# A change to a kernel

A Trainium2 kernel in raw Bass. Each change is traced through the code before it is run; then its result is given, and at the end why.

## The inputs

From the reference program:

~~~python
D_MODEL = 1024
BATCH = 1
SEQ = 512
DEPTH = 1
DEC_BATCH = 8
DEC_SEQ = 4
PAST_LEN = 4096
PAGE_SIZE = 128
N_META = 16
MIX_WIDTH = D_MODEL
GDN_WIDTH = MIX_WIDTH // 2
CONF_WIDTH = MIX_WIDTH - GDN_WIDTH
GDN_HEAD_DIM = 128
GDN_HEADS = GDN_WIDTH // GDN_HEAD_DIM
GDN_CONV = 4
GDN_CHUNK = 64
QKV_WIDTH = 3 * GDN_WIDTH
CONF_CONV = 31
IN_WIDTH = QKV_WIDTH + GDN_WIDTH + 2 * GDN_HEADS + 2 * CONF_WIDTH
N_KEYS = 128
N_EXPERTS = N_KEYS * N_KEYS
PEER_HEADS = 8
PEER_KEY_DIM = 128
PEER_TOPK = 16
PEER_BLOCK = 128
DT_MIN = 0.001
DT_MAX = 0.1
EPS = 1e-6
kernel_name = 'gdn_conformer_peer_hybrid_step'
_drawn_inputs = setup_inputs
def setup_inputs(seed: int = 0) -> dict:
    key = jax.random.key(seed)
    ks = jax.random.split(key, 24)
    f32 = jnp.float32
    def nrm(k, shape, scale):
        return scale * jax.random.normal(k, shape, f32)
    dt = jnp.exp(jax.random.uniform(ks[7], (DEPTH, GDN_HEADS), f32, math.log(DT_MIN), math.log(DT_MAX)))
    return {
        'x_prompt': nrm(ks[0], (BATCH, SEQ, D_MODEL), 1.0),
        'x_sample': nrm(ks[1], (DEC_BATCH, DEC_SEQ, D_MODEL), 1.0),
        'state_gdn': nrm(ks[2], (DEPTH, DEC_BATCH, GDN_HEADS, GDN_HEAD_DIM, GDN_HEAD_DIM), 0.05),
        'state_qkv_conv': nrm(ks[3], (DEPTH, DEC_BATCH, GDN_CONV - 1, QKV_WIDTH), 1.0),
        'state_conf_conv': nrm(ks[4], (DEPTH, DEC_BATCH, CONF_CONV - 1, CONF_WIDTH), 1.0),
        'meta_tokens': nrm(ks[5], (N_META, D_MODEL), 1.0),
        'norm_mix_w': 1.0 + nrm(ks[6], (DEPTH, D_MODEL), 0.02),
        'w_in': nrm(ks[8], (DEPTH, D_MODEL, IN_WIDTH), D_MODEL ** -0.5),
        'conv_qkv_w': nrm(ks[9], (DEPTH, GDN_CONV, QKV_WIDTH), GDN_CONV ** -0.5),
        'a_log': jnp.log(jax.random.uniform(ks[10], (DEPTH, GDN_HEADS), f32, 1.0, 16.0)),
        'dt_bias': dt + jnp.log(-jnp.expm1(-dt)),
        'gdn_norm_w': 1.0 + nrm(ks[11], (DEPTH, GDN_HEAD_DIM), 0.02),
        'conf_dw_w': nrm(ks[12], (DEPTH, CONF_CONV, CONF_WIDTH), CONF_CONV ** -0.5),
        'conf_dw_b': nrm(ks[13], (DEPTH, CONF_WIDTH), 0.02),
        'conf_ln_w': 1.0 + nrm(ks[14], (DEPTH, CONF_WIDTH), 0.02),
        'conf_ln_b': nrm(ks[15], (DEPTH, CONF_WIDTH), 0.02),
        'w_out': nrm(ks[16], (DEPTH, MIX_WIDTH, D_MODEL), MIX_WIDTH ** -0.5),
        'norm_ffn_w': 1.0 + nrm(ks[17], (DEPTH, D_MODEL), 0.02),
        'w_query': nrm(ks[18], (DEPTH, D_MODEL, PEER_HEADS * 2 * PEER_KEY_DIM), D_MODEL ** -0.5),
        'sub_keys': nrm(ks[19], (DEPTH, PEER_HEADS, 2, N_KEYS, PEER_KEY_DIM), PEER_KEY_DIM ** -0.5),
        'expert_u': nrm(ks[20], (DEPTH, N_EXPERTS, D_MODEL), D_MODEL ** -0.5),
        'expert_v': nrm(ks[21], (DEPTH, N_EXPERTS, D_MODEL), PEER_HEADS ** -0.5),
        'final_norm_w': 1.0 + nrm(ks[22], (D_MODEL,), 0.02),
    }
def setup_inputs(seed=0):
    import zlib
    import numpy as np
    out = dict(_drawn_inputs(seed))
    spreads = {}
    factors = {'gdn_norm_w': 36.311,
     'conf_ln_w': 29.482,
     'conf_ln_b': 30.477,
     'final_norm_w': 22.467,
     'norm_ffn_w': 16.386}
    for name, (base, spread) in spreads.items():
        noise = np.random.default_rng([zlib.crc32(name.encode()), seed]).standard_normal(out[name].shape)
        drawn = base * np.exp(spread * noise) if base else spread * noise
        out[name] = jnp.asarray(drawn.astype(out[name].dtype))
    for name, factor in factors.items():
        out[name] = (out[name] * factor).astype(out[name].dtype)
    return out
~~~

## The kernel

This version passes the check below. Parts that the changes do not touch are left out, as marked.

~~~python
from contextlib import ExitStack
import numpy as np
import concourse.bass as bass
from concourse import mybir
F32 = mybir.dt.float32
F32R = mybir.dt.float32r
U32 = mybir.dt.uint32
BF16 = mybir.dt.bfloat16
ALU = mybir.AluOpType
ACT = mybir.ActivationFunctionType
AX = mybir.AxisListType
P = 128
D = 1024
KT = D // P
META, SEQ, NSEQ, STEPS = 16, 512, 8, 4
TP = META + SEQ
TS = NSEQ * STEPS
NT = TP + TS
TB = 112
NTB = NT // TB
HALF = NT // 2
HEADS, DH = 4, 128
QC, CC = 4, 31
QKV, GW, CW = 1536, 512, 512
NQ, NG = QKV // P, CW // P
INW = QKV + GW + 2 * HEADS + 2 * CW
QEXT = (QC - 1) + TP
QSEG = (QC - 1) + STEPS
CEXT = (CC - 1) + TP
CSEG = (CC - 1) + STEPS
# ... lines 31 to 36 left out
CHUNKS = [(0, 128), (128, 128), (256, 128), (384, 128), (512, 16), (TP, TS)]
# ... lines 38 to 82 left out
class Steps:
    def __init__(self, sem, counts):
        self.sem, self.counts, self.n = sem, counts, 0
    def op(self, ins, *name):
        ins.then_inc(self.sem, 1)
        self.n += 1
        if name:
            self.counts[name] = self.n
        return ins
    def now(self, eng):
        if self.n:
            eng.wait_ge(self.sem, self.n)
    def wait(self, eng, *name):
        eng.wait_ge(self.sem, self.counts.get(name, 1))
def linear_blocks():
    z0, ab0 = QKV, QKV + GW
    v0 = ab0 + 2 * HEADS
    blocks = [("ab", 0, [("in", ab0, P)])]
    blocks += [("qkv", i, [("in", WB * i, WB)]) for i in range(QKV // WB)]
    glu = [("glu", c, [("in", v0 + P * c, P), ("in", v0 + CW + P * c, P)]) for c in range(NG)]
    z = [("z", i, [("in", z0 + WB * i, WB)]) for i in range(GW // WB)]
    blocks[1:1] = [glu[0]]
    blocks += [glu[1], z[0], z[1], glu[3], glu[2]]
    blocks += [("out", i, [("out", WB * i, WB)]) for i in range(D // WB)]
    blocks += [("query", i, [("query", WB * i, WB)]) for i in range(2 * PH * KD // WB)]
# ... lines 108 to 114 stand in the diff
def build(nc, ins, outs, counts):
    (x_prompt, x_sample, state_gdn, state_qkv, state_conf, meta, norm_mix_w, w_in, conv_qkv_w, a_log,
     dt_bias, gdn_norm_w, conf_dw_w, conf_dw_b, conf_ln_w, conf_ln_b, w_out, norm_ffn_w, w_query,
     sub_keys, expert_uT, expert_u, expert_v, final_norm_w) = ins
    (y_prompt, y_sample, gdn_prompt, qkv_prompt, conf_prompt, gdn_sample, qkv_sample, conf_sample) = outs
    WEIGHTS = {"in": w_in[0].rearrange("(k p) n -> p k n", p=P),
               "out": w_out[0].rearrange("(k p) n -> p k n", p=P),
               "query": w_query[0].rearrange("(k p) n -> p k n", p=P)}
    h2_dram = nc.dram_tensor("h2_dram", (NTP, P, D), F32, kind="Internal").ap()
    gate_dram = nc.dram_tensor("gate_dram", (P, NK // GE, NGB, GE, GB), F32, kind="Internal").ap()
    act_dram = nc.dram_tensor("act_dram", (NK // 2, P, 2, TD), F32, kind="Internal").ap()
    ctx = ExitStack()
    with ctx:
        def at(name, shape, dt, word):
            return nc.alloc_sbuf_tensor_at(name, shape, dt, offset=base + 4 * word)
        base = -(-nc.sbuf_base // 64) * 64
        room = (nc.sbuf_top - base) // 4
        used = {"all": 0}
        def place(name, shape, dt=F32, region="all"):
            words = int(np.prod(shape[1:])) * mybir.dt.size(dt) // 4
            words = -(-words // 8) * 8
            t = at(name, shape, dt, used[region])
            used[region] += words
            assert used[region] <= room
            return t
# ... lines 140 to 149 left out
        seq_of = place("seq_of", [TS, NSEQ])
        ones = place("ones", [P, P])
        iota = place("iota", [P, P])
        cols = place("cols", [P, 61])
        dwcols = place("dwcols", [P, CC * NG])
        w_wrow = used["all"]
        wrow = place("wrow", [P, D])
        w_xT = used["all"]
        xT = place("xT", [P, 2, KT, NT], F32R)
        WR = place("WR", [P, 2, 2, KT, WB], F32R)
        RAW = place("RAW", [P, 4, KT, WB])
        late = used["all"]
        raws = late - 4 * KT * WB
        used["x"] = used["m"] = used["p"] = used["n"] = late
        h = place("h", [P, NTP, D], region="n")
        xn = place("xn", [P, 2, D], region="n")
        sq = place("sq", [P, D], region="n")
        ss = place("ss", [P, 3 * 8], region="n")
        xnS = at("xnS", [P, D], F32, room - D)
        acc = at("acc", [P, D], F32, room - D)
        qext = place("qext", [P, 2, QEXT + NSEQ * QSEG], region="m")
        w_g = used["m"]
        used["m"] += -(-(CEXT + NSEQ * CSEG) // 8) * 8
        gext = [at(f"gext{i}", [P, CEXT + NSEQ * CSEG], F32, w)
                for i, w in enumerate((w_g, w_wrow, raws + 3 * KT * WB, raws + 3 * KT * WB + D))]
        gate = place("gate", [P, NT], region="m")
        qkvT = place("qkvT", [P, NQ, NT], region="m")
        cT = place("cT", [P, NG, NT], region="m")
        abT = at("abT", [2 * HEADS, NT], F32, used["m"] - NT)
        zT = place("zT", [P, HEADS, NT], region="m")
# ... lines 180 to 186 stand in the diff
        WQ = place("WQ", [P, HEADS, NSEQ, 2 * STEPS], region="m")
        gls = place("gls", [P, NSEQ, HEADS], region="m")
        gm = place("gm", [TS, NSEQ, HEADS], region="m")
        gdn0 = used["m"]
        used["c"] = gdn0
        crow = place("crow", [61, P], region="c")
        dwrow = place("dwrow", [CC * NG, P], region="c")
        sconf = place("sconf", [120, 2, CW], region="c")
        sqkv = place("sqkv", [NSEQ * (QC - 1), QKV], region="c")
        scT = place("scT", [P, NG, NSEQ * (CC - 1)], region="c")
        used["d"] = gdn0
        used["d1"] = w_xT
        def delta_set(i, region):
            B = {}
            for name, shape in (("KH", [P, HEADS, DH]), ("KHT", [P, HEADS, P]), ("KE", [P, HEADS, DH]),
                                ("RA", [P, HEADS, 2, DH]), ("RB", [P, HEADS, 2, DH])):
                B[name] = place(f"{name}_{i}", shape, region=region)
            B["M"] = [place(f"M{m}_{i}", [P, HEADS, P], region=region) for m in range(8)]
            B["AT"] = place(f"AT_{i}", [P, HEADS, P], region=region)
            B["VN"] = place(f"VN_{i}", [P, HEADS, DH], region=region)
            return B
        SETS = [delta_set(0, "d"), delta_set(1, "d1")]
        assert used["d1"] <= w_xT + 2 * KT * NT
        m0 = gdn0 + 512 * 7
        OS = at("OS", [P, 2, HEADS, DH], F32, late)
        idx = place("idx", [P, PAIRS], U32, region="p")
        sdot = place("sdot", [P, PAIRS], region="p")
        coef = place("coef", [P, PAIRS], region="p")
        gsum = place("gsum", [P, NTP, PH], region="p")
        fs = place("fs", [P, 24], region="p")
        pick = place("pick", [P, NTP, 3, PAIRS], region="p")
        w_rowg = used["p"]
        rowg = place("rowg", [P, 4, D], region="p")
# ... lines 220 to 232 left out
        eqx = at("eqx", [P, 2 * PH, 2 * NT], BF16, w_xT)
        eqa = eqx[:, :, 0:TOPK * TOPK].rearrange("p c (a r) -> p c a r", r=TOPK)
        sel = at("sel", [P, 2 * PH, TOPK // 2, TOPK], BF16, w_wrow)
# ... lines 236 to 238 left out
        stepb = at("stepb", [P, 2 * PH, TOPK, 2], BF16, w_tri)
        topa = at("topa", [P, PH, 2, TOPK], U32, w_tri + 2 * P)
# ... lines 241 to 243 left out
        SS = [at(f"SS{i}", [P, NSEQ, DH], F32, raws + KT * WB + 1024 * i) for i in range(HEADS)]
        CN = at("CN", [TB, 2, CW], F32, raws + 3 * KT * WB)
        lnst = at("lnst", [TB, NTB, 6 + 2 + 2], F32, late + 1088)
        sqb = [at(f"sqb{i}", [P, NT], F32, m0 + 512 + 1024 * i) for i in range(2)]
        RA2 = at("RA2", [P, 3 * CW], F32, raws)
        KTM = at("KTM", [TS, NSEQ * DH], F32, gdn0 + 512 * 3)
        ONB = [at(f"ONB{i}", [P, HEADS, DH], F32, raws + 3 * KT * WB + D + 512 * i) for i in range(2)]
        RA3 = at("RA3", [CC - 1 + TS, CW], F32, late + 1176 + 832)
        keysrow = at("keysrow", [P, 2 * PH, KD], F32, used["n"])
        wrs = raws - 4 * KT * WB
        RAWP = at("RAWP", [P, 4, 2, D], F32, raws)
        WS = at("WS", [P, 4, 2, D], F32R, wrs)
# ... lines 256 to 259 left out
        yo = at("yo", [P, 2, D], F32, w_rowg)
        sq2 = at("sq2", [P, D], F32, w_rowg + 2 * D)
        assert used["e"] <= room - D
        yoT = at("yoT", [P, 3, D], F32, w_Gt)
        hf = at("hf", [P, NTP, D], F32, w_xT)
        yT = at("yT", [P, KT, TD], F32, w_xT + NTP * D)
        assert NTP * D + KT * TD <= 2 * KT * NT
# ... lines 267 to 276 left out
        V = Steps(sem("vector_done"), counts.setdefault("V", {}))
        A = Steps(sem("scalar_done"), counts.setdefault("A", {}))
        T = Steps(sem("tensor_done"), counts.setdefault("T", {}))
        G = Steps(sem("gpsimd_done"), counts.setdefault("G", {}))
# ... lines 281 to 304 left out
        nb = len(BLOCKS)
        first = {k: next(b for b in range(nb) if BLOCKS[b][0] == k) for k in ("ab", "out", "query")}
        raw_count = []
        for b in range(nb):
            raw_count.append(len(BLOCKS[b][2]) + (raw_count[b - 4] if b >= 4 else 0))
# ... lines 310 to 330 left out
        for n, _ in groups(0) + groups(SAMPLE):
# ... lines 332 to 348 left out
        def side_by_side(tile, ln_tile, filler=iter(())):
# ... lines 350 to 358 left out
            for _ in filler:
# ... lines 360 to 364 left out
        WHERE = {(n, ci): i for i, (n, ci, _) in enumerate(GROUPS)}
# ... lines 366 to 388 left out
        def unit_read(eng, u):
            b = max(b for b in range(nb) if UNIT0[b] <= u)
            (V if BLOCKS[b][0] == "out" else A).wait(eng, "unit", u)
# ... lines 392 to 403 left out
        def mixer_out(k):
            return qkvT[:, k, :] if k < HEADS else cT[:, k - HEADS, :]
        GD, BETA, X2, X3, GC, EG, GL, EL, RQ, RK, BEG, EGL, OSS, EQ = range(14)
        def windows(seqs_, n):
            return bass.AP(seqs_.tensor, seqs_.offset, [seqs_.ap[0], seqs_.ap[1], [1, STEPS], [1, n]])
        block = ctx.enter_context(nc.Block())
        @block.sync
        def _(sp):
# ... lines 412 to 423 left out
                             ).then_inc(s, 16)
                sp.dma_start(dst[0:LASTP, ND, :], x_prompt[0, SEQ - LASTP:SEQ, :]).then_inc(s, 16)
                sp.dma_start(dst[LASTP:DB, ND, :], x_sample.rearrange("b s d -> (b s) d")).then_inc(s, 16)
            def load_row(w, s):
                sp.dma_start(wrow[:], w.to_broadcast([P, D])).then_inc(s, 16)
            load_rows(h, x_in)
            load_row(norm_mix_w, row_in[0])
            def mixer_io():
                sp.dma_start(conf_sample[0][:, 0:CC - 1 - STEPS, :], state_conf[0][:, STEPS:CC - 1, :]
                             ).then_inc(out_done, 16)
                for hh in range(HEADS):
                    V.wait(sp, "low", first["out"] + hh // 2)
                    sp.dma_start(SS[hh][:], state_gdn[0].rearrange("b h k v -> h k b v")[hh]).then_inc(ss_in[hh], 16)
                A.wait(sp, "tails")
                V.wait(sp, "tails")
                sp.dma_start(qkv_prompt[0, 0], RA2[0:QC - 1, 0:QKV]).then_inc(out_done, 16)
                for s in range(1, STEPS):
                    sp.dma_start(qkv_sample[0][:, s - 1, :],
                                 RA2[QC - 1 + s:QC - 1 + s + STEPS * (NSEQ - 1) + 1:STEPS, 0:QKV]
                                 ).then_inc(out_done, 16)
                sp.dma_start(conf_prompt[0, 0], RA3[0:CC - 1, :]).then_inc(out_done, 16)
                sp.dma_start(conf_sample[0][:, CC - 1 - STEPS:, :], RA3[CC - 1:, :]).then_inc(out_done, 16)
                V.wait(sp, "su", SAMPLE - 1)
                sp.dma_start(gdn_prompt[0, 0].rearrange("h k v -> k h v"), state[:]).then_inc(out_done, 16)
                sp.wait_ge(out_done, 16 * 8)
# ... lines 449 to 455 stand in the diff
                    load_rows2(h, h_in)
                    load_row(norm_ffn_w, row_in[1])
                if b == first["out"] + 3:
                    sp.dma_start(keysrow[:], sub_keys[0].rearrange("h p k d -> k (h p) d")).then_inc(keys_in, 16)
                if b in (first["out"] + 4, first["out"] + 5):
                    for hh in (2 * (b - first["out"] - 4), 2 * (b - first["out"] - 4) + 1):
                        V.wait(sp, "ss", hh)
                        sp.dma_start(gdn_sample[0].rearrange("b h k v -> h k b v")[hh], SS[hh][:]
                                     ).then_inc(ss_out, 16)
                    sp.wait_ge(ss_out, 32 * (b - first["out"] - 3))
                if b >= 4:
                    V.wait(sp, "low", b - 4)
                at_ = 0
                for name, c0, n in BLOCKS[b][2]:
                    sp.dma_start(RAW[:, b % 4, :, at_:at_ + n], WEIGHTS[name][:, :, c0:c0 + n]
                                 ).then_inc(raw_in[b % 4], 16)
                    at_ += n
                if b == first["query"] + 5:
                    V.wait(sp, "h2", "last")
                    sp.dma_start(h2_dram[0], h[:, 0, :]).then_inc(h2_done, 16)
                    sp.dma_start(h2_dram[1:NTP, 0:DB, :].rearrange("t p d -> p t d"), h[0:DB, 1:NTP, :]
                                 ).then_inc(h2_done, 16)
            Vw = expert_v[0].rearrange("(p k) d -> p k d", p=NK)
            def load_pair(m):
                slot = (m + 1) % 4
# ... lines 481 to 556 left out
        def _(pool):
# ... lines 558 to 572 left out
            def op(ins, *name):
                G.op(ins, *name)
                G.now(pool)
# ... lines 576 to 586 left out
            keep(pos[:], ALU.is_gt, BIG, 0, [[-1, P]], 1)
            def within(m, width, fill, inner):
                n_ = m.shape[1] // (width if inner else 1)
                v = m.rearrange("p (b w) -> p b w", w=width) if inner else m
                tail = [[0, width]] if inner else []
                keep(v, ALU.is_ge, fill, 0, [[-width, n_]] + tail, 1)
                keep(v, ALU.is_ge, fill, width - 1, [[width, n_]] + tail, -1)
            op(pool.memset(diag16[:], 1.0))
            within(diag16[:], 16, 0.0, True)
            op(pool.memset(same_s[:], 1.0))
            within(same_s[:], STEPS, 0.0, True)
            op(pool.memset(seq_of[:], 1.0))
            within(seq_of[:], STEPS, 0.0, False)
            op(pool.tensor_copy(tri_s[:], tri[0:TS, 0:TS]))
            within(tri_s[:], STEPS, 0.0, True)
            op(pool.tensor_copy(neg_s[:], neg[0:TS, 0:TS]))
            within(neg_s[:], STEPS, -BIG, True)
            op(pool.tensor_copy(pos_s[:], pos[0:TS, 0:TS]))
            within(pos_s[:], STEPS, BIG, True)
            op(pool.iota(iota[:], pattern=[[1, P]], base=0, channel_multiplier=0,
                         allow_small_or_imprecise_dtypes=True), "masks")
            T.wait(pool, "xT", 1, NTB - 1, 1)
            V.wait(pool, "xn", 1, NTB - 1)
            op(pool.memset(qext[:, :, 0:QC - 1], 0.0))
            op(pool.memset(gext[0][:, 0:CC - 1], 0.0))
# ... lines 612 to 617 stand in the diff
                    in_offset=bass.IndirectOffsetOnAxis(ap=idx[:, s_ % PAIRS:s_ % PAIRS + 1], axis=0)
                ).then_inc(rowg_in[s_ % 4], 16)
            for n in range(NK):
                pool.wait_ge(u_high, n + 1)
                if GATE0 <= n <= GATE_END:
                    pool.wait_ge(oh_ready, max(b for b in range(NBAT) if gate_at(b) <= n) + 1)
                pool.tensor_tensor(ws(n)[:, 1], raw(n), ws(n)[:, 0].bitcast(F32), ALU.subtract).then_inc(u_low, 1)
                for s_ in GATHER_AT.get(n, ()):
                    if s_ == 0:
                        V.wait(pool, "idx")
                    if s_ >= 4:
                        pool.wait_ge(dot_done, s_ - 3)
                    gather(expert_u[0], s_)
            for s_ in range(PAIRS):
                if s_ < 4:
                    pool.wait_ge(dot_done, PAIRS - 3 + s_)
                else:
                    pool.wait_ge(axpy_done, s_ - 3)
                gather(expert_v[0], PAIRS + s_)
        @block.tensor
        def _(pe):
            mm = pe.matmul
            G.wait(pe, "ident")
            def constants():
                pe.wait_ge(small_in, 160)
                pe.transpose(bank[4][:, 0:61], crow[:], ident[0:61, 0:61])
                T.op(pe.transpose(bank[4][:, 128:128 + CC * NG], dwrow[:], ident[0:CC * NG, 0:CC * NG]), "cols")
# ... lines 645 to 647 left out
                for c in range(NG):
# ... lines 649 to 663 left out
            def linear(b, between=lambda n: None):
                kind, _, parts = BLOCKS[b]
# ... lines 666 to 725 left out
            for c in range(NG):
                last = pe.transpose(bank[7][0:CC - 1 + TS, P * c:P * c + P], ctail[:, c, :], ident[:])
# ... lines 728 to 739 left out
            def tile(ci):
# ... lines 741 to 825 left out
                if s_:
                    for hh in range(HEADS):
# ... lines 828 to 831 left out
                        for q in range(NSEQ):
# ... lines 833 to 839 left out
                    yield "qs"
                    each("qs", lambda b2, i, hh: pe.transpose(b2[0:c, i * P:(i + 1) * P],
                                                              M[2][:, 1, hh * TS:(hh + 1) * TS], ident[:]), P)
                else:
                    if ci:
                        V.wait(pe, "su", ci - 1)
                    yield "ws"
                    each("ws", lambda b2, i, hh: mm(b2[0:c, i * P:(i + 1) * P], M[2][:, hh, 0:c], state[:, hh, :]),
                         P, (A, "wT"))
                    yield "qs"
                    each("qs", lambda b2, i, hh: mm(b2[0:c, i * P:(i + 1) * P], qkvT[:, hh, c0:c0 + c],
                                                    state[:, hh, :]), P)
                yield "o1"
                each("o1", lambda b2, i, hh: mm(b2[0:c, i * P:(i + 1) * P], AT[0:c, hh, 0:c], VN[0:c, hh, :]),
                     P, (V, "ws"), (V, "kq"))
                if not s_:
                    yield "su"
                    each("su", lambda b2, i, hh: mm(b2[:, i * P:(i + 1) * P], KE[0:c, hh, :], VN[0:c, hh, :]),
                         P, (V, "KE"))
                yield "on"
                each("on", lambda b2, i, hh: pe.transpose(b2[:, i * c:(i + 1) * c], ONB[ci % 2][0:c, hh, :],
                                                          ident[0:c, 0:c]), c, (V, "onb"))
            def ln_tile(ci):
                t = ci - LN
                if ci == ROOTS:
# ... lines 865 to 871 stand in the diff
                                            ident[:])
                    T.op(last, n, ci)
                yield "ln"
                V.wait(pe, "cn", ci)
                free_bank("ln", ci)
                for c in range(NG):
                    last = pe.transpose(gbank("ln", ci)[:, c * TB:(c + 1) * TB], CN[:, t % 2, c * P:(c + 1) * P],
                                        ident[0:TB, 0:TB])
                T.op(last, "ln", ci)
            side_by_side(tile, ln_tile)
            T.counts["mixer", "last"] = T.n
            def sample_state(hh):
                V.wait(pe, f"ktm{hh}", SAMPLE)
                for i in range(2):
                    if hh >= 2:
                        V.wait(pe, f"su{hh - 2}{i}", SAMPLE)
                    b_ = gbank(f"su{hh}{i}", SAMPLE)
                    for q in range(4):
                        last = mm(b_[:, P * q:P * q + P], KTM[0:TS, P * (4 * i + q):P * (4 * i + q) + P],
                                  SETS[0]["VN"][0:TS, hh, :])
                    T.op(last, f"su{hh}{i}", SAMPLE)
            V.wait(pe, "on", SAMPLE - 1)
            A.wait(pe, "ln", LN + NTB - 1)
            sample_state(0)
            V.wait(pe, "mixlow", "last")
# ... lines 897 to 992 left out
        def _(act):
            def fn(out, in_, f, *name, **kw):
                return A.op(act.activation(out, in_, f, **kw), *name)
            def high(b):
                n = sum(x[2] for x in BLOCKS[b][2])
# ... lines 998 to 1001 left out
            def square(k, t):
# ... lines 1003 to 1009 left out
                A.now(act)
# ... lines 1011 to 1021 left out
            def seqs(ap):
                return ap.rearrange("p (q s) -> p q s", q=NSEQ)
            def evacuate(b):
                kind, i, _ = BLOCKS[b]
                for u in range(UNIT0[b], UNIT0[b + 1]):
# ... lines 1027 to 1041 left out
                    elif kind == "qkv":
# ... lines 1043 to 1048 left out
                        else:
                            k = TP - HALF
# ... lines 1051 to 1057 left out
                    elif kind == "glu":
# ... lines 1059 to 1062 left out
                        k = TP - HALF
                        if n == 0:
                            fn(gext[i][:, CC - 1:CC - 1 + HALF], src, ACT.Copy, "unit", u)
                        elif n == 1:
                            x = seqs(gext[i][:, CEXT:])
                            fn(gext[i][:, CC - 1 + HALF:CEXT], bk[:, 0:k], ACT.Copy)
                            fn(x[:, :, CC - 1:], seqs(bk[:, k:HALF]), ACT.Copy, "unit", u)
                            if i == 0:
                                V.wait(act, "scT")
                            fn(x[:, :, 0:CC - 1], seqs(scT[:, i, :]), ACT.Copy, "seqs", i)
                        else:
                            if n == 2 and b > GLUS[0]:
                                V.wait(act, "glu", BLOCKS[max(g for g in GLUS if g < b)][1])
# ... lines 1076 to 1096 left out
            G.wait(act, "zeros")
            def scalars(b):
                if b == SC_AB:
# ... lines 1100 to 1102 left out
                    A.now(act)
# ... lines 1104 to 1114 left out
                if b >= SC_QK - 1 and b < SC_QK - 1 + HEADS:
                    for c in (2 * (b - SC_QK + 1), 2 * (b - SC_QK + 1) + 1):
                        if c >= 2:
                            T.wait(act, "qk2", c - 2)
                        A.now(act)
                        fn(sqb[c % 2][:], qkvT[:, c, :], ACT.Square, "qk2", c)
            done = 0
            for b in range(first["out"]):
                evacuate(b)
                while done < 2 * sum(x[0] == "qkv" for x in BLOCKS[:b]):
# ... lines 1125 to 1129 left out
            A.counts["qtail",] = A.n
# ... lines 1131 to 1137 left out
            def tile(ci):
# ... lines 1139 to 1172 left out
                if s_:
                    yield "wT"
                    T.wait(act, "wT", ci)
                    for hh in range(HEADS):
                        fn(WQ[:, hh, :, 0:STEPS], seqs(gbank("wT", ci)[:, hh * TS:(hh + 1) * TS]), ACT.Copy)
                        fn(WQ[:, hh, :, STEPS:], seqs(qkvT[:, hh, TP:]), ACT.Copy, "wT", ci)
# ... lines 1179 to 1185 left out
            def ln_tile(ci):
# ... lines 1187 to 1196 left out
                for c in range(NG):
                    fn(cT[:, c, t * TB:(t + 1) * TB], gbank("ln", ci)[:, c * TB:(c + 1) * TB], ACT.Silu, "ln", ci,
                       bias=cols[:, 56 + c:57 + c], scale=cols[:, 52 + c:53 + c])
            side_by_side(tile, ln_tile)
            V.wait(act, "delta")
            A.now(act)
            for k in range(KT):
                fn(xT[:, 0, k, :], mixer_out(k), ACT.Copy, "mixhigh", k)
            A.counts["mixer", "last"] = A.n
# ... lines 1206 to 1301 left out
            for t in range(1, NTP):
                T.wait(act, "y", t)
                A.now(act)
# ... lines 1305 to 1309 left out
        def _(dve):
            def op(ins, *name):
                return V.op(ins, *name)
            def chain(ins, *name):
                V.op(ins, *name)
                V.now(dve)
            tt = dve.tensor_tensor
            def low(b):
                n = sum(x[2] for x in BLOCKS[b][2])
# ... lines 1319 to 1321 left out
            def rsqrt_in(src, dst, scale):
                chain(dve.tensor_scalar(dst, src, scale, EPS, ALU.mult, ALU.add))
            def xnorm(k, t):
                A.wait(dve, "ss", k, t)
                op(dve.tensor_scalar(ss[:, 8 + t:9 + t], ss[:, t:t + 1], 1.0 / D, EPS, ALU.mult, ALU.add), "ms", k, t)
# ... lines 1327 to 1342 left out
            def scalars(b):
                if b == SC_AB:
                    G.wait(dve, "masks")
                    T.wait(dve, "ab")
                    for ci, (c0, c) in enumerate(CHUNKS):
                        op(tt(tok[0:c, GD, ci, :], bank[4][0:c, 8 * ci:8 * ci + 4], dtb[0:c, 0:HEADS], ALU.add))
                        op(dve.tensor_copy(tok[0:c, BETA, ci, :], bank[4][0:c, 8 * ci + 4:8 * ci + 8]), "ab")
                elif b == SC_AB + 1:
                    A.wait(dve, "exps")
                    op(dve.tensor_scalar(tok[:, X2], tok[:, X2], 1.0, None, ALU.add))
                    chain(dve.tensor_scalar(tok[:, X3], tok[:, X3], 1.0, None, ALU.add), "exps")
                    op(dve.reciprocal(tok[:, BETA], tok[:, X2]))
                elif b == SC_AB + 2:
                    A.wait(dve, "ln")
                    chain(dve.scalar_tensor_tensor(tok[:, GD], tok[:, GD], 0.0, tok[:, X3], ALU.max, ALU.add))
# ... lines 1358 to 1360 left out
                    op(tt(gm[:], tok[0:TS, GD, SAMPLE, :].unsqueeze(1).to_broadcast([TS, NSEQ, HEADS]),
                          seq_of[:].unsqueeze(2).to_broadcast([TS, NSEQ, HEADS]), ALU.mult), "gm")
                elif b == SC_CUM:
# ... lines 1364 to 1367 left out
                        op(dve.tensor_copy(tok[0:c, GC, ci, :], bank[5][0:c, 8 * ci:8 * ci + 4]))
                        op(dve.tensor_copy(tok[0:n, GL, ci, :], bank[5][0:n, 8 * ci + 4:8 * ci + 8]))
                    V.now(dve)
                    op(tt(tok[:, EL], tok[:, GL], tok[:, GC], ALU.subtract), "cum")
            def conformer_seqs(c):
                if c == 1:
                    T.wait(dve, "ab")
                n = NSEQ * STEPS
                x = gext[c][:, CEXT:].rearrange("p (q s) -> p q s", q=NSEQ)
                w = dwcols[:, c:]
                A.wait(dve, "seqs", c)
                chain(tt(taps[:].rearrange("p (q s) j -> p q s j", q=NSEQ), windows(x, CC),
                         bass.AP(w.tensor, w.offset, [w.ap[0], [0, NSEQ], [0, STEPS], [NG, CC]]), ALU.mult))
                chain(dve.tensor_reduce(cT[:, c, TP:], taps[:], AX.X, ALU.add))
                op(dve.tensor_scalar(cT[:, c, TP:], cT[:, c, TP:], cols[:, 48 + c:49 + c], None, ALU.add))
            def conformer_conv(c):
                d = cT[:, c, 0:TP]
                for j in range(CC):
                    w = dwcols[:, NG * j + c:NG * j + c + 1]
                    x = gext[c][:, j:j + TP]
                    V.now(dve)
                    if j == 0:
                        op(dve.tensor_scalar(d, x, w, cols[:, 48 + c:49 + c], ALU.mult, ALU.add))
                    else:
# ... lines 1392 to 1399 stand in the diff
                    next(convs)
                    pieces[0] += 1
            op(dve.memset(ss[:], 1.0), "ss0", 1)
            for t in range(NTB):
                xnorm(1, t)
                if t:
                    xlow(1, t - 1)
                if t == 2:
                    low(0)
            xlow(1, NTB - 1)
            low(1)
            T.wait(dve, "cols")
            op(dve.tensor_copy(cols[:], bank[4][:, 0:61]))
            op(dve.tensor_copy(dwcols[:], bank[4][:, 128:128 + CC * NG]))
            T.wait(dve, "sqT")
            op(dve.tensor_copy(sqT[:].rearrange("p c n -> p (c n)"), bank[5][:, 0:24 * NQ]), "sqT")
            T.wait(dve, "scT")
            for i in range(2):
                chain(dve.tensor_copy(scT[:, 2 * i:2 * i + 2, :].rearrange("p c n -> p (c n)"),
                                      bank[6 + i][:, 0:480]), "scT")
            for b in range(first["out"]):
                kind, i, _ = BLOCKS[b]
                if kind == "qkv":
                    for c in (2 * i, 2 * i + 1):
                        e = c % 2
                        A.wait(dve, "unit", UNIT0[b] + 2 * (c % 2) + 1)
                        G.wait(dve, "zeros")
                        x, d = qext[:, e, :], qkvT[:, c, 0:TP]
                        xs = qext[:, e, QEXT:].rearrange("p (q s) -> p q s", q=NSEQ)
                        n = NSEQ * STEPS * QC
                        tp = taps[:].rearrange("p n j -> p (n j)")[:, n * e:n * (e + 1)]
                        op(tt(tp.rearrange("p (q s j) -> p q s j", q=NSEQ, s=STEPS), windows(xs, QC),
                              bass.AP(cols[:].tensor, cols[:, c:].offset,
                                      [cols[:].ap[0], [0, NSEQ], [0, STEPS], [NQ, QC]]), ALU.mult))
                        for j in range(QC):
                            w = cols[:, NQ * j + c:NQ * j + c + 1]
                            if j == 0:
                                chain(dve.tensor_scalar(d, x[:, j:j + TP], w, None, ALU.mult))
                            else:
                                chain(dve.scalar_tensor_tensor(d, x[:, j:j + TP], w, d, ALU.mult, ALU.add))
                        chain(dve.tensor_reduce(qkvT[:, c, TP:], tp.rearrange("p (n j) -> p n j", j=QC), AX.X,
                                                ALU.add))
                        V.counts["qconv", c] = V.n
                elif kind == "glu":
                    c = i
                    x = gext[c][:, CC - 1:CEXT]
                    xs = gext[c][:, CEXT:].rearrange("p (q s) -> p q s", q=NSEQ)
                    A.wait(dve, "unit", UNIT0[b] + 3)
                    op(tt(x, x, gate[:, 0:TP], ALU.mult))
                    chain(tt(xs[:, :, CC - 1:], xs[:, :, CC - 1:],
                             gate[:, TP:].rearrange("p (q s) -> p q s", q=NSEQ), ALU.mult), "glu", c)
# ... lines 1451 to 1457 stand in the diff
                    low(b + 2)
                scalars(b)
                conv_to(CONV_BY.get(b, 0))
            T.wait(dve, "qk2", 2 * HEADS - 1)
            for ci, (c0, c) in enumerate(CHUNKS):
                op(dve.tensor_scalar(tok[0:c, RQ, ci, :], bank[7][0:c, 8 * ci:8 * ci + 4], EPS, None, ALU.add))
                op(dve.tensor_scalar(tok[0:c, RK, ci, :], bank[7][0:c, 8 * ci + 4:8 * ci + 8], EPS, None, ALU.add),
                   "qk2")
            A.wait(dve, "rqk")
            op(dve.reciprocal(tok[:, RQ], tok[:, RQ]))
            chain(dve.reciprocal(tok[:, RK], tok[:, RK]))
            chain(dve.tensor_scalar(tok[:, RQ], tok[:, RQ], float(DH) ** -0.5, None, ALU.mult))
            A.wait(dve, "cum")
            op(tt(tok[:, EQ], tok[:, EG], tok[:, RQ], ALU.mult))
            chain(tt(tok[:, BEG], tok[:, EG], tok[:, BETA], ALU.mult))
            T.wait(dve, "tails")
            chain(dve.tensor_copy(RA3[:], bank[7][0:CC - 1 + TS, :]), "tails")
            def tile(ci):
                c0, c = CHUNKS[ci]
                s_ = ci == SAMPLE
                B = SETS[SET[ci]]
                KH, KHT, KE, RA, RB, M, AT, VN = (B[n_] for n_ in ("KH", "KHT", "KE", "RA", "RB", "M", "AT", "VN"))
                def src(n, width=c, heads=HEADS, rows_=c):
                    T.wait(dve, n, ci)
                    return gbank(n, ci)[0:rows_, 0:heads * width].rearrange("p (h n) -> p h n", h=heads)
# ... lines 1483 to 1492 left out
                V.counts["RA", ci] = V.n
                yield "gb"
                chain(tt(sq_(M[7]), src("gb"), rows(GC, c, ci, c), ALU.subtract), "gb", ci)
                op(tt(sq_(M[6]), sq_(M[7]), mask(pos_s if s_ else pos), ALU.add))
                op(tt(sq_(M[5]), sq_(M[7]), mask(neg_s if s_ else neg), ALU.add), "arg", ci)
# ... lines 1498 to 1513 left out
                chain(tt(sq_(M[4]), sq_(M[4]), src("t1"), ALU.add), "t1", ci)
                if not s_:
# ... lines 1516 to 1518 left out
                    chain(tt(sq_(M[4]), sq_(M[4]), src("t2"), ALU.add), "t2", ci)
                    yield "t3"
                    chain(tt(sq_(M[4]), sq_(M[4]), src("t3"), ALU.add), "t3", ci)
# ... lines 1522 to 1531 left out
                if c == P:
                    A.wait(dve, "r0a", ci)
                    for n, x, y, f in (("r1", RB, RA, ALU.add), ("r2", RA, RB, ALU.add), ("r3", RB, RA, ALU.subtract)):
                        for i, ab in enumerate("ab"):
                            yield n + ab
                            if i == 0:
                                V.now(dve)
                            op(tt(two(y, i), two(x, i), src(n + ab, 256, 2), f), n + ab, ci)
                    R = RA
                if s_:
                    yield "sw", HEADS - 1
                    T.wait(dve, "swh", HEADS - 1)
                    sv = gbank("sw", ci)[:, 0:256].rearrange("p (g x) -> p g x", x=2 * STEPS)
                    for i in range(2):
                        op(dve.tensor_copy(M[2][:, i, :].rearrange("p (g x) -> p g x", x=STEPS),
                                           sv[:, :, STEPS * i:STEPS * (i + 1)]), "sw", ci)
                yield "ws"
                V.now(dve)
# ... lines 1550 to 1557 left out
                chain(tt(O, O, M[3][0:c], ALU.add))
                chain(tt(M[3][0:c], O, O, ALU.mult))
                chain(dve.tensor_reduce(tok[0:c, OSS, ci, :], M[3][0:c], AX.X, ALU.add))
                op(dve.tensor_scalar(tok[0:c, OSS, ci, :], tok[0:c, OSS, ci, :], 1.0 / DH, EPS, ALU.mult, ALU.add),
                   "oss", ci)
                if not s_:
                    yield "su"
                    chain(tt(state[:], state[:], rows(EGL, P, ci, P), ALU.mult))
                    chain(tt(state[:], state[:], src("su", P, HEADS, P), ALU.add), "su", ci)
# ... lines 1567 to 1574 left out
                op(dve.scalar_tensor_tensor(qkvT[:, 0:HEADS, c0:c0 + c], src("on", c, HEADS, P), cols[:, 60:61],
                                            zT[:, :, c0:c0 + c], ALU.mult, ALU.mult), "on", ci)
            def ln_tile(ci):
# ... lines 1578 to 1588 left out
                op(dve.tensor_scalar(lnst[:, t, 8:9], lnst[:, t, 7:8], EPS, None, ALU.add), "cvar", ci)
# ... lines 1590 to 1595 left out
            side_by_side(tile, ln_tile, convs)
            def sample_state(hh):
                if hh:
                    T.wait(dve, f"su{hh - 1}1", SAMPLE)
                op(tt(KTM[:].rearrange("p (b d) -> p b d", b=NSEQ),
                      SETS[0]["KE"][0:TS, hh, :].unsqueeze(1).to_broadcast([TS, NSEQ, DH]),
                      seq_of[:].unsqueeze(2).to_broadcast([TS, NSEQ, DH]), ALU.mult), f"ktm{hh}", SAMPLE)
                dve.wait_ge(ss_in[hh], 16)
                S_ = SS[hh]
                op(tt(S_[:], S_[:], gls[:, :, hh:hh + 1].to_broadcast([P, NSEQ, DH]), ALU.mult))
                yield
                V.now(dve)
                for i in range(2):
                    T.wait(dve, f"su{hh}{i}", SAMPLE)
                    op(tt(S_[:, 4 * i:4 * i + 4], S_[:, 4 * i:4 * i + 4],
                          gbank(f"su{hh}{i}", SAMPLE)[:, :].rearrange("p (q n) -> p q n", q=4), ALU.add),
                       f"su{hh}{i}", SAMPLE)
                V.counts["ss", hh] = V.n
# ... lines 1614 to 1619 left out
            V.counts["mixlow", "last"] = V.n
            for _ in state_:
# ... lines 1622 to 1624 left out
            V.counts["mixer", "last"] = V.n
            for b in range(first["out"], first["query"]):
                i = BLOCKS[b][1]
# ... lines 1628 to 1630 left out
                for t in range(NTP):
# ... lines 1632 to 1634 left out
                    op(tt(x, x, bank[(UNIT0[b] + t) % 4][0:n, 0:WB], ALU.add), "unit", UNIT0[b] + t)
                    V.counts["h2", t] = V.n
# ... lines 1637 to 1641 left out
                for _ in state_:
# ... lines 1643 to 1648 left out
            V.counts["h2", "last"] = V.n
# ... lines 1650 to 1653 left out
            def top(best_, besti_, v, n):
                for c in range(n):
                    op(dve.max(best_(c)[:, 0:8], v(c)))
                V.now(dve)
# ... lines 1658 to 1660 left out
                V.now(dve)
# ... lines 1662 to 1664 left out
                V.now(dve)
# ... lines 1666 to 1668 left out
                V.now(dve)
# ... lines 1670 to 1672 left out
                V.now(dve)
            for b in range(first["query"], nb):
                if b + 2 < nb:
                    low(b + 2)
                for ct in (2 * (b - first["query"]), 2 * (b - first["query"]) + 1):
                    A.wait(dve, "score", ct)
                    for _ in top(lambda t: best[0:PT[t][1], t, ct, :], lambda t: besti[0:PT[t][1], t, ct, :],
                                 lambda t: sring[0:PT[t][1], ct % 4, t, :], NTP):
                        pass
                    V.counts["top1", ct] = V.n
            def level_two(t):
# ... lines 1684 to 1687 left out
                def sums(a0, a1, w):
                    shape = [n, PH, a1 - a0, w]
                    return tt(cv[:, :, at_:at_ + (a1 - a0) * w].rearrange("p h (a b) -> p h a b", b=w),
                              av[:, :, a0:a1].unsqueeze(3).to_broadcast(shape),
                              bv[:, :, 1, 0:w].unsqueeze(2).to_broadcast(shape), ALU.add)
# ... lines 1693 to 1725 left out
                chain(tt(lv, a2[:, :, :, 0, :], a2[:, :, :, 1, :], ALU.add))
                for x in range(2):
                    op(dve.tensor_reduce(pick[0:n, t, x].rearrange("p (h r) -> p h r", h=PH),
                                         lv.rearrange("p (h x) a r -> p h x r a", x=2)[:, :, x], AX.X, ALU.add))
                V.now(dve)
                yield
            def weigh(t):
# ... lines 1733 to 1736 left out
                chain(dve.tensor_reduce(gs, gv, AX.X, ALU.add))
# ... lines 1738 to 1771 left out
            def dot(s_):
# ... lines 1773 to 1775 left out
                dve.tensor_tensor_reduce(junk[:], rowg[:, s_ % 4, :], xnP, 1.0, 0.0, ALU.mult, ALU.add,
# ... lines 1777 to 1781 left out
            def axpy(s_):
# ... lines 1783 to 1785 left out
                dve.scalar_tensor_tensor(acc[:], rowg[:, s_ % 4, :], coef[:, s_:s_ + 1], acc[:], ALU.mult, ALU.add
# ... lines 1787 to 1792 left out
            op(dve.tensor_scalar(firsts[:, 0, WIDE:, :],
                                 iota[:, WIDE:TOPK].unsqueeze(2).to_broadcast([P, TOPK - WIDE, TOPK]),
                                 float(NARROW), float(WIDE * (TOPK - NARROW)), ALU.mult, ALU.add))
            chain(dve.tensor_copy(firsts[:, 1], iota[:, 0:TOPK].unsqueeze(2).to_broadcast([P, TOPK, TOPK])))
            for _ in level_two(0):
                pass
            op(dve.scalar_tensor_tensor(idx[:], pick[:, 0, 0, :], float(NK), pick[:, 0, 1, :], ALU.mult, ALU.add),
               "idx")
            A.wait(dve, "xnP")
            for i, _ in enumerate(level_two(1)):
                if i in (4, 6, 8):
                    next_dot()
            for i, _ in enumerate(level_two(2)):
# ... lines 1806 to 1812 left out
            later = (None for t in range(3, NTP) for _ in level_two(t))
# ... lines 1814 to 1822 left out
            for _ in range(PAIRS - dots_by(NBAT - 1)):
                next_dot()
            op(dve.memset(acc[:], 0.0))
            for e in range(NK):
# ... lines 1827 to 1842 left out
                if e == AX_END + 2:
                    dve.wait_ge(axpy_done, PAIRS)
                    dve.wait_ge(hf_in, 32)
                    op(tt(hf[:, 0, :], hf[:, 0, :], acc[:], ALU.add), "hf", 0)
                if e == AX_END + 6:
                    A.wait(dve, "ss", 3, 0)
                    op(dve.tensor_scalar(fs[:, 8:9], fs[:, 0:1], 1.0 / D, EPS, ALU.mult, ALU.add), "ms", 3, 0)
# ... lines 1850 to 1863 left out
            for t in range(1, NTP):
# ... lines 1865 to 1867 left out
                op(dve.tensor_scalar(fs[0:DB, 8 + t:9 + t], fs[0:DB, t:t + 1], 1.0 / D, EPS, ALU.mult, ALU.add),
# ... lines 1869 to 1874 left out
OUTPUTS = [(1, SEQ, D), (NSEQ, STEPS, D), (1, 1, HEADS, DH, DH), (1, 1, QC - 1, QKV), (1, 1, CC - 1, CW),
           (1, NSEQ, HEADS, DH, DH), (1, NSEQ, QC - 1, QKV), (1, NSEQ, CC - 1, CW)]
def kernel(**inputs):
    from concourse import bacc
    from concourse.bass_utils import run_bass_kernel_spmd
    counts = {}
    for _ in range(2):
# ... lines 1882 to 1892 left out
        build(nc, ins, outs, counts)
    r = run_bass_kernel_spmd(nc, [arrays], core_ids=[0])
    return tuple(r.results[0][f"out_{i}"] for i in range(len(OUTPUTS)))
~~~

## The check

Each version is built for the chip and then run in the instruction-level simulator with its race detector on. The run must end, and the outputs must be finite and agree with the reference within bounds. A version can fail by a data race, a semaphore race, a deadlock, NaN or inf, wrong values, a read of memory that it has not written, or a refusal by the build. The simulator fills memory that was never written with NaN and refuses most reads of bytes that still belong to an earlier tile.

## Change 1, to the kernel above

~~~diff
--- before.py
+++ after.py
@@ -108,7 +108,7 @@
     return blocks
 BLOCKS = linear_blocks()
 GLUS = [b for b, x in enumerate(BLOCKS) if x[0] == "glu"]
-CONV_BY = {2: 5, 3: 10, 4: 16, 5: 21, 6: 26, 7: CC, 9: CC + 12, 10: CC + 26, 11: 2 * CC + 4, 12: 2 * CC + 10}
+CONV_BY = {9: 10, 10: 20, 11: CC, 12: CC + 6}
 UNIT0 = [0]
 for _kind, _, _parts in BLOCKS:
     UNIT0.append(UNIT0[-1] + (NTP if _kind == "out" else 2 * sum(n for _, _, n in _parts) // P))
@@ -180,7 +180,8 @@
         sqT = place("sqT", [P, NQ, NSEQ * (QC - 1)], region="m")
         qtail = place("qtail", [P, NQ, (QC - 1) + TS], region="m")
         ctail = place("ctail", [P, NG, (CC - 1) + TS], region="m")
-        taps = place("taps", [P, NSEQ * STEPS, CC], region="m")
+        taps = at("taps", [P, NSEQ * STEPS, CC], F32, late + 20000)
+        ctmp = place("ctmp", [P, NT], region="m")
         tok = place("tok", [P, 14, len(CHUNKS), HEADS], region="m")
         state = place("state", [P, HEADS, DH], region="m")
         dtb = place("dtb", [P, 2 * HEADS], region="m")
@@ -449,7 +450,7 @@
             for b in range(nb):
                 if b == first["out"] + 2:
                     mixer_io()
-                    V.wait(sp, "cconv", 2)
+                    G.wait(sp, "cconv", 2)
                     V.wait(sp, "mixlow", "last")
                     T.wait(sp, "mixer", "last")
                     A.wait(sp, "mixer", "last")
@@ -612,6 +613,25 @@
             op(pool.memset(gext[1][:, 0:CC - 1], 0.0))
             op(pool.memset(tok[:], 1.0))
             op(pool.memset(state[:], 0.0), "zeros")
+            for c in (0, 2):
+                V.wait(pool, "glu", c)
+                if c == 2:
+                    op(pool.memset(gext[2][:, 0:CC - 1], 0.0))
+                    G.now(pool)
+                d = cT[:, c, 0:TP]
+                for j in range(CC):
+                    w = dwcols[:, NG * j + c:NG * j + c + 1]
+                    x = gext[c][:, j:j + TP]
+                    if j == 0:
+                        op(pool.tensor_scalar(d, x, w, cols[:, 48 + c:49 + c], ALU.mult, ALU.add))
+                    else:
+                        op(pool.tensor_scalar(ctmp[:, 0:TP], x, w, None,
+                                              ALU.mult))
+                    G.now(pool)
+                    if j:
+                        op(pool.tensor_tensor(d, d, ctmp[:, 0:TP], ALU.add))
+                        G.now(pool)
+                G.counts["cconv", c] = G.n
             def gather(table, s_):
                 pool.indirect_dma_start(
                     out=rowg[:, s_ % 4, :], out_offset=None, in_=table,
@@ -865,7 +885,8 @@
                     return
                 for n in ("cs", "cn"):
                     yield n
-                    V.wait(pe, "cconv", 2)
+                    V.wait(pe, "cconv", 3)
+                    G.wait(pe, "cconv", 2)
                     free_bank(n, ci)
                     for c in range(NG):
                         last = pe.transpose(gbank(n, ci)[0:TB, c * P:(c + 1) * P], cT[:, c, t * TB:(t + 1) * TB],
@@ -1392,8 +1413,7 @@
                         op(dve.scalar_tensor_tensor(d, x, w, d, ALU.mult, ALU.add))
                     V.counts["cconv", c] = V.n
                     yield
-            glus = [BLOCKS[b][1] for b in GLUS]
-            convs = (None for c in glus for _ in conformer_conv(c))
+            convs = (None for c in (1, 3) for _ in conformer_conv(c))
             pieces = [0]
             def conv_to(n):
                 while pieces[0] < n:
@@ -1451,7 +1471,7 @@
                     op(dve.tensor_copy(ctail[:, c, 0:CC - 1], x[:, TP - (CC - 1):]))
                     op(dve.tensor_copy(ctail[:, c, CC - 1:].rearrange("p (q s) -> p q s", q=NSEQ),
                                        xs[:, :, CC - 1:]), "ctail")
-                    if c >= 2:
+                    if c == NG - 1:
                         op(dve.memset(gext[c][:, 0:CC - 1], 0.0))
                     conformer_seqs(c)
                 if b + 2 < nb:
~~~

### Trace

1. Hunks in order.
 - `CONV_BY` is reduced to the pieces of two DVE convolutions.
 - `taps` moves from region "m" to the fixed word `late + 20000`, and `ctmp` takes a place in "m".
 - SP waits `G ... "cconv", 2` in place of V.
 - Pool gains 31-tap convolutions for c = 0 and 2, over `gext`, `dwcols`, `cols`, `ctmp` and `cT`.
 - PE waits V cconv 3 and G cconv 2.
 - DVE convolves only (1, 3).
 - The DVE head memset stays for c = 3 only.

2. `CONV_BY`: block order is ab 0, glu0 1, qkv 2 to 7, glu1 8, z 9 and 10, glu3 11, glu2 12. The target is 10 pieces at b=9, 20 at b=10, 31 at b=11 (all of c=1) and 37 at b=12 (six of c=3). gext[1] is ready at 8 and gext[3] at 11, so no piece precedes its `"glu"` product on DVE. The other 25 pieces are the `filler` of `side_by_side`, whose pacing is left out.

3. `taps`: which bytes does `late + 20000` hold? Region "m" in words, each entry rounded up to 8:
 - qext 2·587 gives 1176, gext[0] 832, gate 560, qkvT 6720, cT 2240, zT 2240: 13768.
 - sqT 288, qtail 424, ctail 248, ctmp 560, tok 336, state 512, dtb 8: 16144.
 - WQ 256, gls 32, gm 32: 16464.

 So `gdn0 = late + 16464`, and `taps`, 32·31 = 992 words, covers late+20000 to late+20992. No free space stands behind that constant, so the tenants of that range need checking.

4. Region "c" starts at gdn0: crow 128, dwrow 128, sconf 1024, sqkv 1536, so scT starts at gdn0+2816 = late+19280. Each scT channel is 8·30 = 240 words. Channel 3 is late+20000 to late+20240, exactly the first 240 words of `taps`.

 Who writes there, and when? DVE fills scT once, before the block loop. At block 1 `conformer_seqs(0)` writes all of `taps[:]`. Each qkv channel writes 128 words at `n * e`, words 0 to 256. At block 11 ACT then does `fn(x[:, :, 0:CC - 1], seqs(scT[:, i, :]), ACT.Copy, "seqs", i)` with i=3. It reads tap products, not the sample history. Nothing printed refills scT.

 Is that read also a race? `low(11)` is issued by DVE at b=9, after `conformer_seqs(1)` has ended with `chain`, so block 11's operands follow those writes. `conformer_seqs(3)` waits `A ... "seqs", 3`. The accesses look ordered, and on a chip the damage here would be finite wrong data in the sample convolution of channel group 3.

5. The next tenant is `sqb`: `m0 = gdn0 + 3584`, and sqb[0] starts at `m0 + 512` = late+20560 and runs 560 words to late+21120. Its first 432 words are the last 432 of `taps`. sqb[1] starts at late+21584 and is clear.

 ACT writes sqb[0] at `fn(sqb[c % 2][:], qkvT[:, c, :], ACT.Square, "qk2", c)` for even c, in the four blocks from `SC_QK - 1`. Every `conformer_seqs` writes all of taps; the qkv uses reach only word 256. The clash therefore needs blocks 8, 11 or 12.

6. Is there an order between them? The printed waits before the Square are `T.wait(act, "qk2", c - 2)` and `A.now(act)`; neither names taps. On the DVE side `conformer_seqs(c)` waits A "unit" n=3 and A "seqs", which ACT issues during evacuation. With scalars issued after that evacuation, the Square of the same block is not covered. Nor does DVE wait for the PE qk2 reads of sqb[0] until after the block loop.

 The value of `SC_QK` is left out. Channels 6 and 7 come from qkv block 3, at index 5, and are squared at `SC_QK + 2`. A window of 5 to 8 meets glu1 at block 8 with c=6; 6 to 9, 7 to 10 and 8 to 11 also contain block 8; 9 to 12 contains glu3 and glu2. For the `Square` itself, only a window ending by block 7 escapes. The Trainium skill's architecture page says engines run in parallel and synchronize only through semaphores, so program position gives no order here.

7. The same words later belong to SETS[0]: RB's tail, M0 and part of M1. DVE's last taps use ends in a chained reduce at block 12, before the delta tiles. That reuse follows from DVE's own waits and, for M1, which ACT writes first, from ACT's waits on later DVE instructions.

8. Pool, c=0: `V.wait(pool, "glu", 0)` follows the gate product and the DVE copies of cols and dwcols. j=0 writes d; each later j writes `ctmp`, waits `G.now`, adds to d, and waits again. All operands are SBUF fp32, which GpSimd may access. DVE writes only `cT[:, c, TP:]`, disjoint from `0:TP`. ctmp has 560 words for 528, and j=1 writes it before the first read.

9. Pool, c=2: the head of gext[2] is cleared by Pool after "glu" 2, with `G.now` before j=0. DVE reads only from CC-1 on for ctail and the sample windows past CEXT. Could SP refill RAW slot 3 underneath? Block 15 is `first["out"] + 2`, and there SP waits `G.wait(sp, "cconv", 2)` and V "mixlow". The refill is closed.

10. PE transposes all four cT groups after V cconv 3 and G cconv 2. Each engine runs its channels in order, so those counts cover 0 and 1 too. Is there a cycle? Pool needs only V "glu", and DVE reaches glu 2 with no wait on the new G counts. No deadlock appears.

11. Ranking: the overwritten scT channel is certain and on a chip would give finite wrong values. The overlap of taps with sqb[0] lets ACT and DVE write the same words with no printed wait between them, for every late enough square window; the race detector meets that during the run, before outputs are compared. The unseen constant leaves the overwritten scT channel as the strong alternative. The forecast is a data race on the relocated `taps`.

Verdict before the run: it fails with a data race (chance of passing: 3 in 100).

### Result

The version failed with a data race.

~~~text
RaceCondition: Single-core race (core 0)
WRITE(sqb0_163) without proper synchronization with prior op READ(taps_86) which is DVE instruction #158, but this WRITE is only synchronized with DVE instructions through #151.
Prior Instruction I-18061 : DVE TensorReduce wait:S[vector_done]>=157 out=[dt.float32@cT_80_set+1088:[[2240, 128], [1, 32]]] in=[dt.float32@taps_86_set:[[992, 128], [31, 32], [1, 31]]] op=AluOpType.add axis=AxisListType.X  update:S[vector_done]++1
Current Instruction I-15465 : ACT Activation wait:S[scalar_done]>=126 out=[dt.float32@sqb0_163_set:[[560, 128], [1, 560]]] in=[dt.float32@qkvT_79_set:[[6720, 128], [1, 560]], 0, 1, 0] func=ActivationFunctionType.Square  update:S[scalar_done]++1
~~~

## Trying a fix

Steps 5 and 6 found it: I-18061, the DVE reduce for `cT` channel 1, reads `taps`; ACT's I-15465 writes `sqb0` with DVE ordered only through #151. `late + 20000` is at fault, also for step 4's `scT`. `m0 + 512 * 5` avoids both.

~~~diff
--- before.py
+++ after.py
@@ -181,5 +181,4 @@
         qtail = place("qtail", [P, NQ, (QC - 1) + TS], region="m")
         ctail = place("ctail", [P, NG, (CC - 1) + TS], region="m")
-        taps = at("taps", [P, NSEQ * STEPS, CC], F32, late + 20000)
         ctmp = place("ctmp", [P, NT], region="m")
         tok = place("tok", [P, 14, len(CHUNKS), HEADS], region="m")
@@ -210,4 +209,5 @@
         assert used["d1"] <= w_xT + 2 * KT * NT
         m0 = gdn0 + 512 * 7
+        taps = at("taps", [P, NSEQ * STEPS, CC], F32, m0 + 512 * 5)
         OS = at("OS", [P, 2, HEADS, DH], F32, late)
         idx = place("idx", [P, PAIRS], U32, region="p")
~~~

`taps` now covers gdn0+6144 to gdn0+7136: past region "c", which ends at gdn0+3776, and past `sqb[1]`, which ends at gdn0+5680. Of the printed buffers only M5 and M6 of SETS[0] share it, and DVE's last reduce is chained before its delta tiles. Region "m" does not grow. Risks are a left-out tensor on those words and the left-out pacing of the 25 remaining pieces of c=3 before `ONB` reuses `gext[3]`. A pass is likely. Chance of passing: 82 in 100.

The patched version passed the check.

The patched version passed in the simulator and was not run on a chip. The patch cures the fault: `taps` shares no word with `sqb[0]` or `scT`, no wait is added, and the Pool convolutions stay. Its words are still a fixed offset under M5 and M6 of SETS[0]. The pass bears out the forecast's two bets on left-out lines, the tensors there and the pacing before `ONB`.

## Why change 1 failed

Two engines that use the same words, at least one of them writing, need semaphore waits that order the two uses: by the Trainium skill's architecture page, engines synchronize only through semaphores. Before the change, `place("taps", ..., region="m")` gave `taps` words below `gdn0`, apart from `sqb[0]` and `scT`, so the `Square` needed no order after the reduce.

A chip would be exposed too: if ACT's write came between the tap products and the reduce, the reduce would sum squares into `cT` (not run). The overwritten `scT` words would corrupt values there whatever the timing (not run).

The trace in hindsight. The forecast was right. Steps 5 and 6 decided it: the 432 shared words and the missing order between `Square` and the uses of `taps`.

Step 4 says that `conformer_seqs(1)` ends with `chain`, which is inexact: its last instruction is a plain `op` on `cT`, and the two before it, which use `taps`, are chained, so the order claimed there holds. Step 6 puts the wait on A "unit" n=3 in `conformer_seqs`; it stands in the block loop before that call, which changes nothing in the argument. Step 6 rested on the left-out `SC_QK`. The message settles it in part: the `Square` reads `qkvT` from offset 0, channel 0, and is reported against block 8's reduce, so the window likely starts at block 8 or 9, not at 5, 6 or 7. The reported pair is the reduce's read followed by ACT's write; the two writes that step 11 names meet on the same words.

Step 4's second fault, `scT` channel 3 overwritten by `conformer_seqs(0)`, is not what this run reported, and its effect on the outputs was not shown; the patched version does not have it. The patched version also passes with the Pool convolutions of steps 8 to 10 in place.

To carry over. When a buffer moves from an allocator to a fixed word, compute its range and find every buffer, placed by an allocator or by offset, that overlaps it. Then look for semaphore waits, direct or through a chain, that order each pair of uses on different engines of which at least one writes, and check that no value still needed lies underneath.
